# A change to a kernel

A Trainium2 kernel in raw Bass. Each change is traced through the code before it is run; then its result is given, and at the end why.

## The inputs

From the reference program:

~~~python
D_MODEL = 2048
BATCH = 1
SEQ = 512
DEPTH = 1
DEC_BATCH = 8
DEC_SEQ = 4
PAST_LEN = 4096
PAGE_SIZE = 128
D_RNN = D_MODEL // 2
RNN_HEADS = 8
RNN_HEAD_DIM = D_RNN // RNN_HEADS
RNN_CONV_W = 4
LRU_C = 8.0
D_CONV = D_MODEL // 2
CONV_W = 31
N_KEYS = 128
N_EXPERTS = N_KEYS * N_KEYS
PEER_HEADS = 8
PEER_TOPK = 16
D_KEY = 256
D_HALF = D_KEY // 2
PEER_BLOCK = 128
EPS = 1e-6
IN_COLS = 2 * D_RNN + 2 * D_CONV + 2 * D_MODEL
kernel_name = 'hawk_conformer_peer_hybrid_step'
_drawn_inputs = setup_inputs
def setup_inputs(seed: int = 0) -> dict:
    key = jax.random.key(seed)
    ks = jax.random.split(key, 32)
    nrm = jax.random.normal
    f32 = jnp.float32
    u_lam = jax.random.uniform(ks[10], (DEPTH, D_RNN), f32, 0.9, 0.999)
    sig_lam = u_lam ** (1.0 / LRU_C)
    lam = jnp.log(sig_lam) - jnp.log1p(-sig_lam)
    return {
        'x_prompt': nrm(ks[0], (BATCH, SEQ, D_MODEL), f32),
        'x_sample': nrm(ks[1], (DEC_BATCH, DEC_SEQ, D_MODEL), f32),
        'state_rnn_conv': nrm(ks[2], (DEPTH, DEC_BATCH, RNN_CONV_W - 1, D_RNN), f32),
        'state_rnn_h': 0.5 * nrm(ks[3], (DEPTH, DEC_BATCH, D_RNN), f32),
        'state_cm_conv': 0.5 * nrm(ks[4], (DEPTH, DEC_BATCH, CONV_W - 1, D_CONV), f32),
        'g_mix': 1.0 + 0.02 * nrm(ks[5], (DEPTH, D_MODEL), f32),
        'w_in': nrm(ks[6], (DEPTH, D_MODEL, IN_COLS), f32) * D_MODEL ** -0.5,
        'w_rconv': nrm(ks[7], (DEPTH, RNN_CONV_W, D_RNN), f32) * RNN_CONV_W ** -0.5,
        'b_rconv': 0.01 * nrm(ks[8], (DEPTH, D_RNN), f32),
        'w_r': nrm(ks[9], (DEPTH, RNN_HEADS, RNN_HEAD_DIM, RNN_HEAD_DIM), f32) * RNN_HEAD_DIM ** -0.5,
        'b_r': 0.01 * nrm(ks[11], (DEPTH, D_RNN), f32),
        'w_i': nrm(ks[12], (DEPTH, RNN_HEADS, RNN_HEAD_DIM, RNN_HEAD_DIM), f32) * RNN_HEAD_DIM ** -0.5,
        'b_i': 0.01 * nrm(ks[13], (DEPTH, D_RNN), f32),
        'lam': lam,
        'w_a': nrm(ks[14], (DEPTH, D_RNN, D_MODEL), f32) * D_RNN ** -0.5,
        'w_cconv': nrm(ks[15], (DEPTH, CONV_W, D_CONV), f32) * CONV_W ** -0.5,
        'b_cconv': 0.01 * nrm(ks[16], (DEPTH, D_CONV), f32),
        'ln_g': 1.0 + 0.02 * nrm(ks[17], (DEPTH, D_CONV), f32),
        'ln_b': 0.01 * nrm(ks[18], (DEPTH, D_CONV), f32),
        'w_b': nrm(ks[19], (DEPTH, D_CONV, D_MODEL), f32) * D_CONV ** -0.5,
        'w_out': nrm(ks[20], (DEPTH, D_MODEL, D_MODEL), f32) * D_MODEL ** -0.5,
        'g_ffn': 1.0 + 0.02 * nrm(ks[21], (DEPTH, D_MODEL), f32),
        'w_q': nrm(ks[22], (DEPTH, D_MODEL, PEER_HEADS * D_KEY), f32) * D_MODEL ** -0.5,
        'keys1': nrm(ks[23], (DEPTH, PEER_HEADS, N_KEYS, D_HALF), f32) * D_HALF ** -0.5,
        'keys2': nrm(ks[24], (DEPTH, PEER_HEADS, N_KEYS, D_HALF), f32) * D_HALF ** -0.5,
        'u_tab': nrm(ks[25], (DEPTH, N_EXPERTS, D_MODEL), f32) * D_MODEL ** -0.5,
        'v_tab': 0.25 * nrm(ks[26], (DEPTH, N_EXPERTS, D_MODEL), f32),
        'g_final': 1.0 + 0.02 * nrm(ks[27], (D_MODEL,), f32),
    }
def setup_inputs(seed=0):
    import zlib
    import numpy as np
    out = dict(_drawn_inputs(seed))
    spreads = {}
    factors = {'b_r': 21.518,
     'b_i': 8.0,
     'b_cconv': 4.781,
     'ln_g': 4.267,
     'ln_b': 7.125,
     'g_ffn': 3.164,
     'g_final': 7.938}
    for name, (base, spread) in spreads.items():
        noise = np.random.default_rng([zlib.crc32(name.encode()), seed]).standard_normal(out[name].shape)
        drawn = base * np.exp(spread * noise) if base else spread * noise
        out[name] = __import__('jax').numpy.asarray(drawn.astype(out[name].dtype))
    for name, factor in factors.items():
        out[name] = (out[name] * factor).astype(out[name].dtype)
    return out
~~~

## The kernel

This version passes the check below. Parts that the changes do not touch are left out, as marked.

~~~python
import concourse.bass as bass
from concourse import mybir
from contextlib import ExitStack
F32 = mybir.dt.float32
F32R = mybir.dt.float32r
I32 = mybir.dt.int32
U32 = mybir.dt.uint32
ALU = mybir.AluOpType
ACT = mybir.ActivationFunctionType
AX = mybir.AxisListType
P = 128
D = 2048
DC = D // P
CH = 1024
CC = CH // P
TP = 512
NB, NS = 8, 4
TS = NB * NS
# ... lines 19 to 29 left out
HEADS = 8
TOPK = 16
UNITS = 4 * HEADS + 2
SLOTS = 4
EPS = 1e-6
LRU_C = 8.0
LOW = -3.0e38
PAIR = ((0, 1), (2, 3))
NA, NBT = P + TS, 3 * P
COLS = (slice(NBT, T), slice(0, NBT))
WIDTH = (NA, NBT)
TILES = (slice(0, 2), slice(2, 5))
UNITS_A = HEADS + 2
UNITS_B = 3 * HEADS
ROWS_A = UNITS_A * TOPK
SLOTS_U, SLOTS_V = 3, 2
V_LAG = TOPK + 2
# ... lines 47 to 53 stand in the diff
PER_CHUNK = 20 + CW + 4
ARENA_AT = 16512
ARENA = 53072
KP = 8
PIECE = KP * P
R_WR, R_BR, R_BRG, R_BIG, R_LAM = 0, 4, 5, 6, 7
R_WC, R_BC, R_LNG, R_LNB, R_GM = 8, 39, 40, 41, 42
R_SRC, R_SH, R_N = 44, 68, 76
E_RCP, E_CCP, E_HP, E_RCS, E_CCS, E_HS, E_N = 0, 3, 33, 34, 58, 90, 98
def steps_branch(m):
    return 14 + 12 * m, 26 + 12 * m
def steps_out(j):
# ... lines 66 to 71 stand in the diff
    def mark(self, ins):
        ins.then_inc(self.sem, 1)
        self.n += 1
    def link(self, ins, alone=False):
        self.mark(ins)
        self.eng.wait_ge(self.sem, self.base + self.n)
        if alone:
            part(self.eng)
    def before(self, back):
        self.eng.wait_ge(self.sem, self.base + self.n + 1 - back)
    def enter(self, i, per):
        self.start, self.per = self.base + self.n, per
        self.base, self.n = i * per + self.start, 0
    def leave(self, trips):
        assert self.n == self.per, (self.n, self.per)
        self.base, self.n = self.start + trips * self.per, 0
def part(eng):
    eng.nop(nofuse=True)
def hybrid_step(nc, x_prompt, x_sample, state_rnn_conv, state_rnn_h, state_cm_conv, g_mix, w_in,
# ... lines 91 to 100 left out
    u_rows = u_tab.rearrange("l e d -> (l e) d")
    v_rows = v_tab.rearrange("l e d -> (l e) d")
    xs_rows = x_sample.rearrange("b s d -> (b s) d")
    xs_out = y_sample.rearrange("b s d -> (b s) d")
    with ExitStack() as ctx:
        def sb(name, n, dt=F32):
            return ctx.enter_context(nc.sbuf_tensor(name, [P, n], dt))
        def sem(name):
            return ctx.enter_context(nc.semaphore(name))
# ... lines 110 to 156 left out
        u_b = [region(at, D) for at in (o_w + 4 * PIECE, o_w + 6 * PIECE, o_u, 2 * D)]
        v_b = [region(at, D) for at in (o_u + D, o_u + 2 * D, 3 * D, o_2)]
        xfb = [region(at, D) for at in (o_w, o_w + 2 * PIECE, o_h)]
        xf = [xa[:, 0, :], xa[:, 1, :], xfb[0], xfb[1], xfb[2]]
# ... lines 161 to 163 left out
        def xn_tile(u):
            return xna[:, u >> 3, :] if u < UNITS_A else xnb[:, (u - UNITS_A) >> 3, :]
        def xnt(g, k):
            return xnta[:, k, :] if g == 0 else xntb[k // CC][:, k % CC, :]
        def scores(u):
            if HEADS <= u < UNITS_A:
                return sc_s[:, u - HEADS]
            t, h = (3, u) if u < HEADS else divmod(u - UNITS_A, HEADS)
# ... lines 172 to 176 left out
        diag = reg_k.rearrange("p (k m) -> p k m", m=P)
        rows = reg_d[:, 0:CH]
# ... lines 179 to 186 left out
        rg, th, t1, t2, cg = (cut(T) for _ in range(5))
# ... lines 188 to 200 left out
        w_all = cutm(UNITS * TOPK)
        idx_all = cutm(UNITS * TOPK).bitcast(I32)
# ... lines 203 to 206 left out
        ident = sel[:, 0, :]
# ... lines 208 to 210 left out
        sp_a, sp_b, sp_c, sp_d = (small[:, 16 + 8 * j:24 + 8 * j] for j in range(4))
        ssq, rstd, eps = small[:, 48:53], small[:, 56:61], small[:, 64:65]
        mask = small[:, 68:72]
        at2 = [0]
        def cutf(n, dt=None):
            at2[0] += n
            v = reg_g[:, at2[0] - n:at2[0]]
            return v if dt is None else v.bitcast(dt)
        eq = cutf(512)
        scur = eq[:, 0:256].rearrange("p (s k) -> p s k", s=2)
        swork, cwork = eq[:, 256:512].rearrange("p (s k) -> p s k", s=2), eq[:, 256:512]
        cand = cutf(256)
        top = cutf(32).rearrange("p (s k) -> p s k", s=2)
        topi = cutf(32, U32).rearrange("p (s k) -> p s k", s=2)
        topf = cutf(32).rearrange("p (s k) -> p s k", s=2)
        sv, si = cutf(16), cutf(16, U32)
# ... lines 227 to 233 stand in the diff
        assert at2[0] <= 1216
        ps = ctx.enter_context(nc.psum_tensor("ps", [P, 4, 1024], F32))
        halves = [ps[:, j, :].rearrange("p (a n) -> p a n", a=2)[:, :, 0:TH] for j in range(4)]
        def bank(b):
            return ps[:, b // 2, 512 * (b % 2):512 * (b % 2) + 512]
        acc = [ps[:, 2 * j:2 * j + 2, :].rearrange("p a n -> p (a n)") for j in range(2)]
        const_ready = sem("const_ready")
        rows_in, cm_in, keys_in = sem("rows_in"), sem("cm_in"), sem("keys_in")
        x_in = [sem(f"x_in{t}") for t in range(NT)]
        ssq_ready, rms_sqrt, xn_ready = sem("ssq_ready"), sem("rms_sqrt"), sem("xn_ready")
        stagedT, staged_read = sem("stagedT"), sem("staged_read")
        xT_done, xT_act, xT_dve = sem("xT_done"), sem("xT_act"), sem("xT_dve")
        exp_lam, lam_abs, lru_ready = sem("exp_lam"), sem("lam_abs"), sem("lru_ready")
        w_landed = [sem(f"w_landed{s}") for s in range(4)]
        hi_ready = [sem(f"hi_ready{s}") for s in range(4)]
        lo_ready = [sem(f"lo_ready{s}") for s in range(4)]
# ... lines 250 to 264 left out
        ga_done, gb_done, ba_done, bb_done = sem("ga_done"), sem("gb_done"), sem("ba_done"), sem("bb_done")
        sga_ready, sgb_ready = sem("sga_ready"), sem("sgb_ready")
        a_gated, merged_ready = sem("a_gated"), sem("merged_ready")
        out_done = sem("out_done")
        outT_ready = [sem(f"outT_ready{j}") for j in range(2)]
        outX_done = [sem(f"outX_done{j}") for j in range(2)]
        x1_ready = [sem(f"x1_ready{j}") for j in range(2)]
        gffn_in, gfin_in = sem("gffn_in"), sem("gfin_in")
        q_done = sem("q_done")
        qT_ready = [sem(f"qT_ready{j}") for j in range(2)]
        s_done = [sem(f"s_done{j}") for j in range(2)]
        s_read = [sem(f"s_read{j}") for j in range(2)]
        s4_read = [sem(f"s4_read{j}") for j in range(2)]
        sc_zero = sem("sc_zero")
        ua_landed = [sem(f"ua_landed{s}") for s in range(SLOTS_U)]
        va_landed = [sem(f"va_landed{s}") for s in range(SLOTS_V)]
# ... lines 281 to 288 stand in the diff
        out_p, out_a = sem("out_p"), sem("out_a")
        dve_step, pool_step = sem("dve_step"), sem("pool_step")
        pe_counts = [ca_done, cb_done, xr_done, yr_done, igate_done, ga_done, gb_done, ba_done, bb_done,
                     *outX_done, *s_done, *half_used, w_used, out_used, q_used]
        act_counts = [rg_ready, ig_ready, cg_ready, sga_ready, sga_ready, sgb_ready, sgb_ready,
                      *outT_ready, *qT_ready, *s_read]
        dve_counts = [glu_ready, ha_ready, xcv_ready, merged_ready, merged_ready, a_gated, a_gated, w_ready,
                      *x1_ready, *s4_read]
        x1_d = nc.dram_tensor("x1_kept", (P, 3 * D), F32, kind="Internal").ap()
        block = ctx.enter_context(nc.Block())
        @block.sync
        def _(sp):
            for t in range(NT - 1):
                sp.dma_start(xt[:, t, :], x_prompt[0, t * P:(t + 1) * P, :]).then_inc(x_in[t], 16)
            for g in range(4):
                sp.dma_start(xt[g * TS:(g + 1) * TS, NT - 1, :], xs_rows).then_inc(x_in[NT - 1], 16)
            for r, src in [(R_WR, w_rconv[0]), (R_BR, b_rconv), (R_BRG, b_r), (R_BIG, b_i), (R_LAM, lam),
# ... lines 306 to 308 left out
                sp.dma_start(rows[r:r + src.shape[0], :], src).then_inc(rows_in, 16)
            def piece(s, w, half, col, free):
                sp.wait_ge(*free)
                part(sp)
                cols = bass.ds(col, P) if not isinstance(col, int) else slice(col, col + P)
# ... lines 314 to 318 left out
            with sp.Fori(0, CC) as c:
# ... lines 320 to 328 left out
            def columns(w, col, ks, frees, s0=0):
                for n, free in enumerate(frees):
                    sp.wait_ge(*free)
                    part(sp)
                    cols = bass.ds(col, 2 * P) if not isinstance(col, int) else slice(col, col + 2 * P)
# ... lines 334 to 341 left out
            def branch_weights(g, freed):
                branch_pieces(0, g, freed)
                with sp.Fori(1, PAIRS) as i:
                    row, used = i * 2 + (DC * g + 1), i * 8 + 8 * PAIRS * g
                    branch_pieces(i, g, ((w_used, used), (ba_done, row), (w_used, used + 1), (bb_done, row)))
            def out_weights(g, between):
# ... lines 348 to 350 left out
                with sp.Fori(1, PAIRS) as i:
# ... lines 352 to 354 left out
            def query_weights(g):
# ... lines 356 to 358 left out
                with sp.Fori(1, HEADS) as i:
                    used = i * 3 + (3 * HEADS * g + 1)
                    columns(w_q_v, i * 2 * P, 0, ((q_used, used - 2), (q_used, used - 1), (q_used, used),
                                                  (q_done, i + (HEADS * g + 2))))
# ... lines 363 to 377 left out
            branch_weights(1, ((q_used, used - 2), (q_used, used - 1), (q_used, used), (q_done, HEADS + 2)))
# ... lines 379 to 382 left out
            sp.wait_ge(q_done, 2 * HEADS + 2)
            sp.wait_ge(x1_out, 16)
            kept = x1_d.rearrange("p (k t n) -> p k t n", t=3, n=P)
            for t in range(3):
                sp.dma_start(xfb[t].rearrange("p (k n) -> p k n", n=P), kept[:, :, t, :]).then_inc(x1_back, 16)
            sp.dma_start(gfin, g_final.partition_broadcast(P)).then_inc(gfin_in, 16)
            for n, (dst, t) in enumerate(((y_prompt[0, 3 * P:4 * P, :], 0), (xs_out, 1), (y_prompt[0, 0:P, :], 2),
# ... lines 390 to 394 left out
        def _(pool):
# ... lines 396 to 400 left out
            step.link(nc.gpsimd.affine_select(out=ident, in_=ident, compare_op=ALU.not_equal, fill=1.0,
                                              base=0, pattern=[[-1, P]], channel_multiplier=1))
            for g in range(4):
                q = slice(g * TS, (g + 1) * TS)
                step.link(nc.gpsimd.memset(mask[q, g:g + 1], 1.0))
                step.link(nc.gpsimd.tensor_copy(sel[q, 1, 0:TS], ident[q, q]))
# ... lines 407 to 416 left out
            def gather(rows_ap, slot, landed, idx, k):
                part(pool)
                pool.indirect_dma_start(out=slot, out_offset=None, in_=rows_ap,
                                        in_offset=bass.IndirectOffsetOnAxis(ap=idx[:, k:k + 1], axis=0)
                                        ).then_inc(landed, 16)
# ... lines 422 to 427 left out
            pool.wait_ge(xp_ready, 5)
            pool.dma_start(xa[:, 0, :], x_prompt[0, NBT:TP, :]).then_inc(x_again, 16)
            for g in range(4):
                pool.dma_start(xa[g * TS:(g + 1) * TS, 1, :], xs_rows).then_inc(x_again, 16)
            pool.wait_ge(silu_ready, 2 * CC)
            pool.wait_ge(exT_read, 1)
            for p in range(ROWS_A + V_AHEAD):
                if p < ROWS_A:
                    if p % TOPK == 0:
                        pool.wait_ge(routed, p // TOPK + 1)
                    if p >= SLOTS_U:
                        pool.wait_ge(dot_a, p - SLOTS_U + 1)
                    gather(u_rows, u_a[p % SLOTS_U], ua_landed[p % SLOTS_U], idx_all, p)
                v = p - V_AHEAD
                if v >= 0:
# ... lines 443 to 478 stand in the diff
                act.sem_inc(s, 1)
            def high(slots, use):
                for s in slots:
                    act.wait_ge(w_landed[s], use * 16 + 16)
                    nc.scalar.activation(whi[s], wraw[s], ACT.Copy).then_inc(hi_ready[s], 1)
            def sum_squares(t, x, n):
                act.wait_ge(ssq_ready, n * NT + t)
                nc.scalar.activation(junk, x[:, t, :], ACT.Square, accum_out=ssq[:, t:t + 1]).then_inc(ssq_ready, 1)
            def root(n, tiles=slice(0, NT)):
                act.wait_ge(ssq_ready, (2 * NT if n > 1 else 0) + tiles.stop)
                nc.scalar.activation(rstd[:, tiles], ssq[:, tiles], ACT.Sqrt, bias=eps, scale=1.0 / D).then_inc(rms_sqrt, 1)
            act.wait_ge(const_ready, 1)
            for t in range(NT):
                act.wait_ge(x_in[t], 64 if t == NT - 1 else 16)
                sum_squares(t, xt, 0)
            root(1)
            act.wait_ge(stagedT, 1)
            for b in range(2):
                last = nc.scalar.activation(par[:, 4 * b:4 * b + 4, :],
                                            ps[:, 2, 512 * b:512 * b + 4 * R_N].rearrange("p (c r) -> p c r", r=R_N),
                                            ACT.Copy)
            last.then_inc(staged_read, 1)
            act.wait_ge(staged_read, 1)
            for k in range(DC):
                act.wait_ge(xT_done, k + 1)
                nc.scalar.activation(xh[:, k, :], ps[:, k % 4, 0:T], ACT.Copy,
# ... lines 505 to 507 left out
            for n in range(2):
                act.wait_ge(stagedT, 2 + n)
                for b in range(2):
                    c = 4 * n + 2 * b
                    last = nc.scalar.activation(cmT[:, c:c + 2, :],
                                                ps[:, n, 512 * b:512 * b + 480].rearrange("p (c r) -> p c r", r=240),
                                                ACT.Copy)
                last.then_inc(staged_read, 1)
            for s in range(2):
                act.wait_ge(stagedT, 4 + s)
                nc.scalar.activation(keysT[:, s].rearrange("p h k -> p (h k)"), ps[:, 2 + s, :], ACT.Copy).then_inc(staged_read, 1)
# ... lines 519 to 523 left out
            def one(ap, c):
                return ap[:, c:c + 1] if isinstance(c, int) else ap[:, bass.ds(c, 1)]
            def channel_chunk(c, more):
# ... lines 527 to 529 left out
                nc.scalar.activation(xrpad[:, RW - 1:RW - 1 + TH], halves[0][:, 0, :], ACT.Copy)
                nc.scalar.activation(xrpad[:, RW - 1 + TH:RW - 1 + TP], halves[0][:, 1, 0:TP - TH], ACT.Copy)
                nc.scalar.activation(xr_s[:, :, RW - 1:RPAD],
                                     halves[0][:, 1, TP - TH:TH].rearrange("p (b s) -> p b s", s=NS), ACT.Copy)
                nc.scalar.activation(xr_s[:, :, 0:RW - 1],
                                     par[:, c, R_SRC:R_SH].rearrange("p (b j) -> p b j", j=RW - 1),
                                     ACT.Copy).then_inc(xr_padded, 1)
# ... lines 537 to 557 left out
            with act.Fori(0, CC - 1) as c:
# ... lines 559 to 590 left out
            nc.scalar.activation(rows_out[0:E_N, :], ps[0:E_N, 3, :], ACT.Copy).then_inc(exT_read, 1)
# ... lines 592 to 617 left out
            def widen(g, j, src):
                if g == 0:
                    nc.scalar.activation(blockT[j][:, 0:P], src[:, 0:P], ACT.Copy)
                    return nc.scalar.activation(
                        blockT[j][:, P:2 * P].rearrange("p (g t) -> p g t", g=4),
                        src[:, P:NA].unsqueeze(1).to_broadcast([P, 4, TS]), ACT.Copy)
                return nc.scalar.activation(blockT[j], src[:, 0:NBT], ACT.Copy)
# ... lines 625 to 642 left out
            def channels_out(g):
                for k in range(0, DC, 2):
                    act.wait_ge(xT_done, DC * (g + 1) + k + 1)
                    nc.scalar.activation(xnt(g, k), bank(4 + k % 4)[:, 0:WIDTH[g]], ACT.Copy).then_inc(xT_act, 1)
            def head(g, h):
                for j in range(2):
                    act.wait_ge(q_done, HEADS * g + h + 3)
                    act.wait_ge(s_done[j], HEADS * g + h + 1)
                    widen(g, j, bank(4 * (h % 2) + j)).then_inc(qT_ready[j], 1)
                for j in range(2):
                    act.wait_ge(s_done[j], HEADS * g + h + 2)
                    if g == 0:
                        nc.scalar.activation(xp[:, 2 * h + j, NBT:TP], bank(2 + j)[:, 0:P], ACT.Copy).then_inc(s_read[j], 1)
                    else:
                        nc.scalar.activation(xp[:, 2 * h + j, 0:NBT], bank(2 + j)[:, 0:NBT], ACT.Copy).then_inc(s_read[j], 1)
            def stage_scores(u):
                act.wait_ge(routed, u)
                if u < HEADS or u >= UNITS_A:
                    h = u if u < HEADS else HEADS + (u - UNITS_A) % HEADS
# ... lines 662 to 666 left out
                part(act)
                nc.scalar.activation(scur, scores(u), ACT.Copy).then_inc(staged_scores, 1)
            def exponents(u):
                act.wait_ge(top_ready, u + 1)
                nc.scalar.activation(ex16, sv, ACT.Exp, bias=nmax, accum_out=esum).then_inc(exp_ready, 1)
            def gelu_unit(u, dotted, n):
                act.wait_ge(dotted, n)
                act.wait_ge(w_ready, u + 1)
                nc.scalar.activation(gel, dots[u % 2], ACT.Gelu_apprx_tanh).then_inc(gelu_ready, 1)
            def expert_steps(first, end):
                for p in range(first, end):
                    u, k = divmod(p, TOPK)
                    if k == 0 and 0 < u <= UNITS_A:
                        gelu_unit(u - 1, dot_a, p)
                    if k == 3 and u < UNITS_A:
                        stage_scores(u + 1)
# ... lines 683 to 690 stand in the diff
            for j in range(DC):
                out_block(0, j)
            square_rows(0)
            channels_out(0)
            act.wait_ge(out_a, 16 * (6 + NB))
            head(0, 0)
            stage_scores(0)
            head(0, 1)
            exponents(0)
            for h in range(2, HEADS):
                head(0, h)
                expert_steps(*STEPS_Q[h])
            for i in range(PAIRS):
                first, end = steps_branch(i)
                expert_steps(first, first + 4)
                gates(1, i)
                expert_steps(first + 4, end)
            for j in range(DC):
                out_block(1, j)
                expert_steps(*steps_out(j))
            square_rows(1)
            channels_out(1)
            act.wait_ge(x1_out, 16)
            for h in range(HEADS):
                head(1, h)
                expert_steps(*steps_query(h))
            expert_steps(steps_query(HEADS)[0], ROWS_A + V_LAG)
            def final_squares(t):
                act.wait_ge(ssq_ready, 2 * NT + t)
# ... lines 720 to 727 stand in the diff
                gelu_unit(UNITS_A + u, dot_b, u * TOPK + (TOPK + SLOTS))
                if u == TIDY:
                    act.wait_ge(acc_read, 2 * HEADS + 2)
                    act.wait_ge(fold_read, 1)
# ... lines 732 to 739 stand in the diff
        @block.vector
        def _(dve):
            for s in dve_counts:
                dve.sem_inc(s, 1)
            dve.sem_inc(dot_b, SLOTS)
            dve.sem_inc(acc_read, 2)
            step = Steps(dve, dve_step)
            mark, link = step.mark, step.link
            stt, tt, ts_ = nc.vector.scalar_tensor_tensor, nc.vector.tensor_tensor, nc.vector.tensor_scalar
            dve.wait_ge(rms_sqrt, 1)
            link(nc.vector.reciprocal(rstd, rstd))
            for t in range(NT):
                ts_(xt[:, t, :], xt[:, t, :], rstd[:, t:t + 1], None, ALU.mult).then_inc(xn_ready, 1)
            for k in range(DC):
                dve.wait_ge(xT_act, k + 1)
                stt(out=xl[:, k, :], in0=ps[:, k % 4, 0:T],
# ... lines 756 to 759 left out
            stt(out=sp_a, in0=lam_c, scalar=-1.0, in1=lam_c, op0=ALU.mult, op1=ALU.max).then_inc(lam_abs, 1)
            dve.wait_ge(exp_lam, 1)
            link(ts_(sp_c, sp_b, 2.0, None, ALU.add))
# ... lines 763 to 766 left out
            for n in (15, 13, 11, 9, 7, 5, 3):
                link(stt(out=sp_d, in0=sp_d, scalar=1.0 / n, in1=sp_c, op0=ALU.add, op1=ALU.mult))
            link(stt(out=sp_d, in0=sp_d, scalar=1.0, in1=sp_b, op0=ALU.add, op1=ALU.mult))
            link(ts_(sp_a, lam_c, -1.0, 0.0, ALU.mult, ALU.max))
            link(stt(out=sp_d, in0=sp_d, scalar=2.0, in1=sp_a, op0=ALU.mult, op1=ALU.add))
# ... lines 772 to 784 left out
            def short_conv(c):
# ... lines 786 to 790 left out
                link(ts_(xcv[:, 0:n4], xrpad[:, 0:n4], par[:, c, R_WR:R_WR + 1], par[:, c, R_BR:R_BR + 1],
                         ALU.mult, ALU.add))
                for k in range(1, RW):
                    ins = stt(out=xcv[:, 0:n4], in0=xrpad[:, k:k + n4], scalar=par[:, c, R_WR + k:R_WR + k + 1],
                              in1=xcv[:, 0:n4], op0=ALU.mult, op1=ALU.add)
# ... lines 796 to 798 left out
            def recurrence_and_unit(c):
# ... lines 800 to 802 left out
                stt(out=t1, in0=t1, scalar=1.0, in1=th, op0=ALU.add, op1=ALU.mult).then_inc(beta2_ready, 1)
# ... lines 804 to 811 left out
                link(nc.vector.tensor_tensor_scan(out=hh, data0=aa, data1=bb, initial=0.0, op0=ALU.mult, op1=ALU.add))
# ... lines 813 to 831 left out
            def long_conv(c, prod, other, splits=()):
                def tap(k):
                    return par[:, c, R_WC + k:R_WC + k + 1]
                windows = bass.AP(glupad.tensor, gl_s.offset, [list(gl_s.ap[0]), [CPAD, NB], [1, NS], [1, CW]])
# ... lines 836 to 838 left out
                mark(ts_(even, glupad[:, 0:TP], tap(0), par[:, c, R_BC:R_BC + 1], ALU.mult, ALU.add))
                mark(ts_(odd, glupad[:, 1:1 + TP], tap(1), None, ALU.mult))
                mark(tt(products, windows, taps, ALU.mult))
                for k in range(2, CW):
                    run = odd if k % 2 else even
                    step.before(2)
                    mark(stt(out=run, in0=glupad[:, k:k + TP], scalar=tap(k), in1=run, op0=ALU.mult, op1=ALU.add))
                    if k == 2:
                        step.before(2)
                        mark(nc.vector.tensor_reduce(sums, products.rearrange("p b s k -> p (b s) k"), AX.X, ALU.add))
# ... lines 849 to 851 left out
                link(ts_(dc[:, c, TP:T], sums, par[:, c, R_BC:R_BC + 1], None, ALU.add))
                tt(even, even, odd, ALU.add).then_inc(dc_ready, 1)
            short_conv(0)
            recurrence_and_unit(0)
            with dve.Fori(0, CC - 2) as c:
# ... lines 857 to 866 left out
            tt(xp[:, :, COLS[0]], xh_f[:, :, COLS[0]], xl_f[:, :, COLS[0]], ALU.add).then_inc(xp_ready, 1)
            long_conv(CC - 1, reg_d[:, 0:TS * CW], acc31)
            def norm_center(g):
# ... lines 870 to 872 left out
                for c in range(CC):
                    tt(dc[:, c, COLS[g]], dc[:, c, COLS[g]], t1[:, COLS[g]], ALU.add).then_inc(centered, 1)
# ... lines 875 to 879 left out
            def merge(g, m):
# ... lines 881 to 888 left out
                tt(merged[g][:, m, :], ga_, gb_, ALU.add).then_inc(merged_ready, 1)
            norm_center(0)
            for q in range(4):
                k = slice(4 * q, 4 * q + 4)
                tt(xp[:, k, COLS[1]], xh_f[:, k, COLS[1]], xl_f[:, k, COLS[1]], ALU.add).then_inc(xp_ready, 1)
# ... lines 894 to 902 left out
            def add_rows(g, j):
                dve.wait_ge(outX_done[j % 2], CC * g + j // 2 + 2)
                if g == 0:
                    col = xa[:, :, j * P:(j + 1) * P]
                    tt(col, col, bank(2 + j % 2)[:, 0:2 * P].rearrange("p (t n) -> p t n", n=P),
                       ALU.add).then_inc(x1_ready[j % 2], 1)
                else:
                    tt(xp[:, j, 0:NBT], xp[:, j, 0:NBT], bank(2 + j % 2)[:, 0:NBT], ALU.add).then_inc(x1_ready[j % 2], 1)
            def normalise_rows(g):
# ... lines 912 to 914 left out
                for t in range(TILES[g].start, TILES[g].stop):
                    if g == 0:
                        stt(out=xna[:, t, :], in0=xa[:, t, :], scalar=rstd[:, t:t + 1], in1=gffn[0],
                            op0=ALU.mult, op1=ALU.mult).then_inc(xn_ready, 1)
                    else:
                        b = t - 2
                        stt(out=xnb[:, b, :].rearrange("p (k n) -> p k n", n=P), in0=xp[:, :, b * P:(b + 1) * P],
# ... lines 922 to 927 left out
            def fifth_tile(h):
                for j in range(2):
# ... lines 930 to 932 left out
                    stt(out=own, in0=bank(6 + j)[:, 0:P], scalar=mask[:, h // 2:h // 2 + 1], in1=own,
                        op0=ALU.mult, op1=ALU.add).then_inc(s4_read[j], 1)
# ... lines 935 to 941 left out
            def route(u):
# ... lines 943 to 946 left out
                link(tt(cand.rearrange("p (a b) -> p a b", a=TOPK),
                        top[:, 0, :].unsqueeze(2).to_broadcast([P, TOPK, TOPK]),
                        top[:, 1, :].unsqueeze(1).to_broadcast([P, TOPK, TOPK]), ALU.add))
# ... lines 950 to 959 left out
                link(nc.vector.tensor_reduce(ei.rearrange("p s k -> p (s k)"), eq3, AX.X, ALU.add))
                link(stt(out=idx_u[u % 2], in0=ei[:, 0, :], scalar=float(NK), in1=ei[:, 1, :],
                         op0=ALU.mult, op1=ALU.add))
                mark(nc.vector.tensor_copy(idx_all[:, u * TOPK:(u + 1) * TOPK], idx_u[u % 2]))
                dve.wait_ge(exp_ready, u + 1)
                link(nc.vector.reciprocal(ersum, esum))
                ts_(gate[u % 2], ex16, ersum, None, ALU.mult).then_inc(routed, 1)
            def expert_weights(u):
                dve.wait_ge(gelu_ready, u + 1)
                dve.wait_ge(routed, u + 1)
                tt(w_all[:, u * TOPK:(u + 1) * TOPK], gel, gate[u % 2], ALU.mult).then_inc(w_ready, 1)
            def dot_row(p):
                u, s = p // TOPK, p % SLOTS_U
                dve.wait_ge(ua_landed[s], 16 * (p // SLOTS_U + 1))
                stt(out=u_a[s], in0=u_a[s], scalar=1.0, in1=xn_tile(u), op0=ALU.mult, op1=ALU.mult,
                    accum_out=dots[u % 2][:, p % TOPK:p % TOPK + 1]).then_inc(dot_a, 1)
            def value_row(v):
                u, s = v // TOPK, v % SLOTS_V
                dve.wait_ge(va_landed[s], 16 * (v // SLOTS_V + 1))
                dve.wait_ge(w_ready, u + 2)
                if v:
                    dve.wait_ge(v_added, v)
                stt(out=xf[u >> 3], in0=v_a[s], scalar=w_all[:, v:v + 1], in1=xf[u >> 3],
                    op0=ALU.mult, op1=ALU.add).then_inc(v_added, 1)
            def expert_steps(first, end):
                for p in range(first, end):
                    u, k = divmod(p, TOPK)
                    if p < ROWS_A:
                        dot_row(p)
                    if k == 1 and 0 < u <= UNITS_A:
                        expert_weights(u - 1)
                    if k == 3 and u < UNITS_A:
# ... lines 992 to 1015 left out
            merge(1, DC - 2)
            merge(1, DC - 1)
            dve.wait_ge(xb_again, 16 * 3)
            for j in range(DC):
                expert_steps(*steps_out(j))
                add_rows(1, j)
            normalise_rows(1)
            channels_out(1)
            for h in range(HEADS):
                expert_steps(*steps_query(h))
            expert_steps(steps_query(HEADS)[0], ROWS_A + V_LAG)
            dve.wait_ge(fold_done, 1)
            nc.vector.tensor_copy(xf[1][0:TS, :], acc[1][0:TS, :]).then_inc(fold_read, 1)
            def dot(u, k):
                s = k % SLOTS
                dve.wait_ge(ub_landed[s], u * (16 * TOPK // SLOTS) + 16 * (k // SLOTS + 1))
# ... lines 1032 to 1038 stand in the diff
            def normalised(tiles, n):
                dve.wait_ge(rms_sqrt, n)
                link(nc.vector.reciprocal(rstd[:, tiles], rstd[:, tiles]))
                for t in range(tiles.start, tiles.stop):
                    stt(out=xf[t], in0=xf[t], scalar=rstd[:, t:t + 1], in1=gfin,
                        op0=ALU.mult, op1=ALU.mult).then_inc(y_ready, 1)
            dve.wait_ge(x1_back, 48)
            dve.wait_ge(gfin_in, 16)
# ... lines 1047 to 1061 stand in the diff
            for s in pe_counts:
                pe.sem_inc(s, 1)
            pe.sem_inc(v_used, TOPK)
            pe.sem_inc(out_done, 2)
            pe.sem_inc(q_done, 2)
            mm, tr = nc.tensor.matmul, nc.tensor.transpose
            pe.wait_ge(const_ready, 1)
            pe.wait_ge(rows_in, 16 * 12)
            for c in range(CC):
                o = 512 * (c // 4) + R_N * (c % 4)
                last = tr(ps[:, 2, o:o + R_N], rows[0:R_N, c * P:(c + 1) * P], ident[0:R_N, 0:R_N])
            last.then_inc(stagedT, 1)
            def tokens_to_channels_all():
                pe.wait_ge(xn_ready, NT)
                for k in range(DC):
                    if k >= 4:
# ... lines 1078 to 1080 left out
                    for t in range(NT - 1):
                        tr(ps[:, k % 4, t * P:(t + 1) * P], xt[:, t, k * P:(k + 1) * P], ident)
                    tr(ps[:, k % 4, TP:T], xt[0:TS, NT - 1, k * P:(k + 1) * P],
                       ident[0:TS, 0:TS]).then_inc(xT_done, 1)
                pe.wait_ge(xT_act, DC)
                pe.wait_ge(xT_dve, DC)
            def tokens_to_channels(g):
                pe.wait_ge(xn_ready, NT + TILES[g].stop)
                for k in range(DC):
                    if k >= 4:
                        pe.wait_ge(xT_dve if k % 2 else xT_act, DC + CC * g + (k - 4) // 2 + 1)
                    if g == 0:
                        tr(bank(4 + k % 4)[:, 0:P], xna[:, 0, k * P:(k + 1) * P], ident)
                        last = tr(bank(4 + k % 4)[:, P:NA], xna[0:TS, 1, k * P:(k + 1) * P], ident[0:TS, 0:TS])
                    else:
                        for t in range(3):
                            last = tr(bank(4 + k % 4)[:, t * P:(t + 1) * P], xnb[:, t, k * P:(k + 1) * P], ident)
                    last.then_inc(xT_done, 1)
# ... lines 1099 to 1102 left out
            for n in range(2):
                for c in range(4):
                    for a in range(2):
                        o = 512 * (c // 2) + 240 * (c % 2) + 120 * a
                        last = tr(ps[:, n, o:o + 120], cmrows[0:120, a, (4 * n + c) * P:(4 * n + c + 1) * P],
                                  ident[0:120, 0:120])
                last.then_inc(stagedT, 1)
            pe.wait_ge(keys_in, 32)
            for s in range(2):
                for h in range(HEADS):
                    last = tr(ps[:, 2 + s, h * P:(h + 1) * P], krows[:, s, h, :], ident)
                last.then_inc(stagedT, 1)
            pe.wait_ge(staged_read, 2)
            def product3(j, pair, n, ready=None):
                for half, s in enumerate(PAIR[pair]):
                    pe.wait_ge(lo_ready[s], n + 1)
                    for q in range(KP):
# ... lines 1120 to 1123 left out
                        for a in range(2):
                            h = slice(a * TH, (a + 1) * TH)
                            mm(halves[j][:, a, :], hi, xh[:, k, h], start=(k == 0), stop=False)
                            mm(halves[j][:, a, :], hi, xl[:, k, h], start=False, stop=False)
                            last = mm(halves[j][:, a, :], lo, xh[:, k, h], start=False, stop=(k == DC - 1))
                    if half == 0:
                        last.then_inc(half_used[pair], 1)
                return last
            def product_pair(outs, s0, pieces, use, g, rhs, used, ready=None):
                n_k = 4 * pieces
                for s in range(s0, s0 + pieces):
                    pe.wait_ge(w_landed[s], use * 16 + 16)
                    for q in range(4):
# ... lines 1137 to 1139 left out
                        for n in range(2):
                            last = mm(outs[n][:, 0:WIDTH[g]], wide[s][:, q, n * P:(n + 1) * P], rhs(k),
                                      start=(k == 0), stop=(k == n_k - 1))
                    if s < s0 + pieces - 1:
                        last.then_inc(used, 1)
                return last
            xc_s = xcv[:, TP + RW - 1:TP + RW - 1 + NB * RPAD].rearrange("p (b j) -> p b j", j=RPAD)[:, :, 0:NS]
            with pe.Fori(0, CC) as c:
# ... lines 1148 to 1156 left out
                for s, (read, done) in enumerate(((xr_padded, rgate_done), (yg_ready, igate_done))):
                    pe.wait_ge(read, c + 1)
                    mm(ps[:, s, 0:TP], gw[:, s, :], xcv[:, 0:TP], start=True, stop=True)
                    mm(ps[:, s, TP:T].rearrange("p (b s) -> p b s", s=NS), gw[:, s, :], xc_s,
# ... lines 1161 to 1192 left out
            def norm_mean(g):
                for c in range(CC):
                    last = mm(bank(3)[:, 0:WIDTH[g]], ones, dc[:, c, COLS[g]], start=(c == 0), stop=(c == CC - 1))
                last.then_inc(mean_done, 1)
            def norm_squares(g):
                sqb = (th, t2)
                for c in range(CC):
                    pe.wait_ge(sq_ready, g * CC + c + 1)
                    last = mm(bank(3)[:, 0:WIDTH[g]], ones, sqb[c % 2][:, COLS[g]], start=(c == 0), stop=(c == CC - 1))
                    last.then_inc(sq_used, 1)
# ... lines 1203 to 1210 left out
            for c in range(CC):
                last = tr(ps[0:E_N, 3, c * P:(c + 1) * P], ex[:, c, :], ident)
            last.then_inc(exT_done, 1)
# ... lines 1214 to 1235 left out
            with pe.Fori(3, PAIRS) as i:
                branch_pair(0, i)
            def back_to_tokens(g, j):
                pe.wait_ge(outT_ready[j % 2], CC * g + j // 2 + 2)
                pe.wait_ge(x1_ready[j % 2], CC * g + j // 2 + 1)
                for t in range(2 + g):
                    last = tr(bank(2 + j % 2)[:, t * P:(t + 1) * P], blockT[j % 2][:, t * P:(t + 1) * P], ident)
                last.then_inc(outX_done[j % 2], 1)
            def score(g, h, j):
# ... lines 1245 to 1247 left out
                for t in range(2 + g):
                    out = bank(6 + j)[:, 0:P] if g == 0 and t == 1 else bank(2 + j)[:, t * P:(t + 1) * P]
                    last = mm(out, blockT[j][:, t * P:(t + 1) * P], keysT[:, j, h, :], start=True, stop=True)
                last.then_inc(s_done[j], 1)
            def second_half(g):
# ... lines 1253 to 1266 left out
                for h in range(HEADS):
# ... lines 1268 to 1271 left out
                    product_pair((bank(n), bank(n + 1)), 0, 4, USES_CC + USES_G * g + 4 * PAIRS + h, g,
                                 xnt_of(g), q_used).then_inc(q_done, 1)
                    if h:
                        score(g, h - 1, 0)
                        score(g, h - 1, 1)
                score(g, HEADS - 1, 0)
                score(g, HEADS - 1, 1)
                for j in range(2):
                    pe.wait_ge(s4_read[j], HEADS + 1)
                    pe.wait_ge(s_read[j], HEADS * (g + 1) + 1)
                    pe.wait_ge(qT_ready[j], HEADS * (g + 1) + 1)
            second_half(0)
            pe.wait_ge(xp_ready, 5)
            with pe.Fori(0, DC // 2) as i:
                branch_pair(1, i)
            second_half(1)
            pe.wait_ge(v_added, ROWS_A)
            for b in range(4):
                last = mm(acc[1][0:TS, b * 512:(b + 1) * 512], sel[:, 1, 0:TS], xf[1][:, b * 512:(b + 1) * 512],
# ... lines 1291 to 1308 stand in the diff
_OUTS = [(1, TP, D), (NB, NS, D), (1, 1, RW - 1, CH), (1, 1, CH), (1, 1, CW - 1, CH),
         (1, NB, RW - 1, CH), (1, NB, CH), (1, NB, CW - 1, CH)]
def kernel(**inputs):
    import numpy as _np
    import concourse.bacc as _bacc
    from concourse.bass_utils import run_bass_kernel_spmd as _run
    nc = _bacc.Bacc("TRN2", target_bir_lowering=False, num_devices=1)
    arrays, args = {}, []
    for name in _INS:
        a = _np.ascontiguousarray(inputs[name])
        arrays[f"in_{name}_dram"] = a
        args.append(nc.dram_tensor(f"in_{name}_dram", a.shape, mybir.dt.from_np(a.dtype), kind="ExternalInput").ap())
    for i, shape in enumerate(_OUTS):
        args.append(nc.dram_tensor(f"out_{i}_dram", shape, F32, kind="ExternalOutput").ap())
    hybrid_step(nc, *args)
    r = _run(nc, [arrays], core_ids=[0])
    return tuple(r.results[0][f"out_{i}_dram"] for i in range(len(_OUTS)))
~~~

## The check

Each version is built for the chip and then run in the instruction-level simulator with its race detector on. The run must end, and the outputs must be finite and agree with the reference within bounds. A version can fail by a data race, a semaphore race, a deadlock, NaN or inf, wrong values, a read of memory that it has not written, or a refusal by the build. The simulator fills memory that was never written with NaN and refuses most reads of bytes that still belong to an earlier tile.

## Change 1, to the kernel above

~~~diff
--- before.py
+++ after.py
@@ -47,7 +47,8 @@
 V_AHEAD = V_LAG + 1
 TIDY = 19
 STEPS_Q = {2: (0, 0), 3: (0, 4), 4: (4, 8), 5: (8, 10), 6: (10, 12), 7: (12, 14)}
-LEAD = 2
+LEAD = 1
+SHARED = tuple(k for k in range(TOPK) if k % 3 == 2)
 USES_CC = 2 * CC
 USES_G = 3 * DC // 2 + DC // 2 + HEADS
 PAIRS = DC // 2
@@ -66,6 +67,7 @@
     return 110 + 2 * j, 112 + 2 * j
 def steps_query(h):
     return 142 + 4 * h, 146 + 4 * h
+PE_ROWS = (tuple(range(TOPK)), tuple(k for k in range(TOPK) if k not in SHARED))
 class Steps:
     def __init__(self, eng, sem):
         self.eng, self.sem, self.base, self.n = eng, sem, 0, 0
@@ -227,7 +229,6 @@
         ab = cutf(32, U32).rearrange("p (s k) -> p s k", s=2)
         abf, ei = cutf(32), cutf(32).rearrange("p (s k) -> p s k", s=2)
         idx_u = [cutf(16, I32) for _ in range(2)]
-        idx_v = [cutf(16, I32) for _ in range(2)]
         dots = [cutf(16) for _ in range(2)]
         gate = [cutf(16) for _ in range(2)]
         gel, ex16, nmax, esum, ersum = cutf(16), cutf(16), cutf(1), cutf(1), cutf(1)
@@ -281,8 +282,9 @@
         ub_landed = [sem(f"ub_landed{s}") for s in range(SLOTS)]
         vb_landed = [sem(f"vb_landed{s}") for s in range(SLOTS)]
         dot_a, v_added, fold_done, fold_read = sem("dot_a"), sem("v_added"), sem("fold_done"), sem("fold_read")
+        end_added = sem("end_added")
         staged_scores, top_ready, exp_ready = sem("staged_scores"), sem("top_ready"), sem("exp_ready")
-        routed, idx_copied = sem("routed"), sem("idx_copied")
+        routed = sem("routed")
         dot_b, gelu_ready, w_ready = sem("dot_b"), sem("gelu_ready"), sem("w_ready")
         diag_ready, v_used, acc_read = sem("diag_ready"), sem("v_used"), sem("acc_read")
         y_ready = sem("y_ready")
@@ -443,36 +445,32 @@
                     if v >= SLOTS_V:
                         pool.wait_ge(v_added, v - SLOTS_V + 1)
                     gather(v_rows, v_a[v % SLOTS_V], va_landed[v % SLOTS_V], idx_all, v)
-            def u_row(u, parity, k):
-                s = k % SLOTS
+            def u_row(u, k):
+                s, e = k % SLOTS, ROWS_A + u * TOPK + k
                 pool.wait_ge(dot_b, u * TOPK + (k + 1))
-                gather(u_rows, u_b[s], ub_landed[s], idx_u[parity], k)
-            def v_row(v, parity, k):
-                s = k % SLOTS
-                pool.wait_ge(v_used, v * TOPK + (k - SLOTS + 1 + TOPK))
-                gather(v_rows, v_b[s], vb_landed[s], idx_v[parity], k)
-            def v_indices(v, parity):
-                nc.gpsimd.tensor_copy(idx_v[parity], idx_all[:, bass.ds(v * TOPK + ROWS_A, TOPK)]).then_inc(idx_copied, 1)
-                pool.wait_ge(idx_copied, v + 1)
+                gather(u_rows, u_b[s], ub_landed[s], idx_all, e)
+            def v_row(v, k):
+                s, e = k % SLOTS, ROWS_A + v * TOPK + k
+                if v < UNITS_B - 1 or k < SLOTS:
+                    pool.wait_ge(v_used, v * TOPK + (k - SLOTS + 1 + TOPK))
+                else:
+                    shared = sum(1 for n in SHARED if n <= k - SLOTS)
+                    pool.wait_ge(v_used, v * TOPK + (k - SLOTS + 1 - shared + TOPK))
+                    pool.wait_ge(end_added, shared)
+                gather(v_rows, v_b[s], vb_landed[s], idx_all, e)
             pool.wait_ge(dot_a, ROWS_A)
-            for u in range(LEAD):
+            pool.wait_ge(routed, UNITS_A + 1)
+            for k in range(TOPK):
+                u_row(0, k)
+            pool.wait_ge(v_added, ROWS_A)
+            pool.wait_ge(q_done, 2 * HEADS + 2)
+            for u in range(1, UNITS_B):
                 pool.wait_ge(routed, UNITS_A + u + 1)
                 for k in range(TOPK):
-                    u_row(u, u, k)
-            pool.wait_ge(v_added, ROWS_A)
-            pool.wait_ge(q_done, 2 * HEADS + 2)
-            with pool.Fori(0, (UNITS_B - LEAD) // 2) as i:
-                for n in range(2):
-                    u = i * 2 + (LEAD + n)
-                    pool.wait_ge(routed, u + (UNITS_A + 1))
-                    v_indices(i * 2 + n, n)
-                    for k in range(TOPK):
-                        u_row(u, n, k)
-                        v_row(i * 2 + n, n, k)
-            for v in range(UNITS_B - LEAD, UNITS_B):
-                v_indices(v, v % 2)
-                for k in range(TOPK):
-                    v_row(v, v % 2, k)
+                    u_row(u, k)
+                    v_row(u - 1, k)
+            for k in range(TOPK):
+                v_row(UNITS_B - 1, k)
         @block.scalar
         def _(act):
             for s in act_counts:
@@ -683,8 +681,8 @@
                         exponents(u + 1)
             def diagonals(v):
                 act.wait_ge(w_ready, UNITS_A + v + 2)
-                for k in range(TOPK):
-                    act.wait_ge(v_used, v * TOPK + (k + 1))
+                for n, k in enumerate(PE_ROWS[v == UNITS_B - 1]):
+                    act.wait_ge(v_used, v * TOPK + (n + 1))
                     part(act)
                     nc.scalar.activation(diag[:, k, :], ident, ACT.Copy,
                                          scale=w_all[:, ROWS_A + v * TOPK + k:ROWS_A + v * TOPK + k + 1]).then_inc(diag_ready, 1)
@@ -720,8 +718,6 @@
                 nc.scalar.activation(xp[:, :, 0:P], xf[t].rearrange("p (k n) -> p k n", n=P), ACT.Square,
                                      accum_out=ssq[:, t:t + 1]).then_inc(ssq_ready, 1)
             for u in range(UNITS_B):
-                if u >= LEAD:
-                    diagonals(u - LEAD)
                 if u < UNITS_B - 1:
                     stage_scores(UNITS_A + u + 1)
                     exponents(UNITS_A + u + 1)
@@ -732,8 +728,7 @@
                     for t in range(NT - 1):
                         final_squares(t)
                     root(4, slice(0, NT - 1))
-            diagonals(UNITS_B - 2)
-            diagonals(UNITS_B - 1)
+                diagonals(u)
             act.wait_ge(acc_read, UNITS_B + 2)
             final_squares(NT - 1)
             root(5, slice(NT - 1, NT))
@@ -1032,7 +1027,7 @@
                 stt(out=u_b[s], in0=u_b[s], scalar=1.0, in1=xn_tile(UNITS_A + u), op0=ALU.mult,
                     op1=ALU.mult, accum_out=dots[u % 2][:, k:k + 1]).then_inc(dot_b, 1)
             def add_unit(v):
-                dve.wait_ge(v_used, v * TOPK + 2 * TOPK)
+                dve.wait_ge(v_used, v * TOPK + TOPK + len(PE_ROWS[v == UNITS_B - 1]))
                 dve.wait_ge(acc_read, v + 2)
                 tile_v = xfb[v >> 3]
                 tt(tile_v, tile_v, acc[v % 2], ALU.add).then_inc(acc_read, 1)
@@ -1047,15 +1042,28 @@
             for u in range(UNITS_B):
                 for k in range(TOPK):
                     dot(u, k)
+                    if k == 1 and u:
+                        expert_weights(UNITS_A + u - 1)
                     if k == 3 and u < UNITS_B - 1:
                         route(UNITS_A + u + 1)
-                expert_weights(UNITS_A + u)
-                if u >= LEAD:
-                    add_unit(u - LEAD)
+                    if k == 5 and u > LEAD:
+                        add_unit(u - LEAD - 1)
                 if u == TIDY + 1:
                     normalised(slice(0, NT - 1), 4)
-            for v in range(UNITS_B - LEAD, UNITS_B):
-                add_unit(v)
+            last = UNITS_B - 1
+            expert_weights(UNITS_A + last)
+            add_unit(last - 1)
+            dve.wait_ge(acc_read, last + 2)
+            dve.wait_ge(w_ready, UNITS_A + UNITS_B + 1)
+            for n, k in enumerate(SHARED):
+                s, e = k % SLOTS, ROWS_A + last * TOPK + k
+                dve.wait_ge(vb_landed[s], last * (16 * TOPK // SLOTS) + 16 * (k // SLOTS + 1))
+                if n:
+                    dve.wait_ge(end_added, n)
+                stt(out=xfb[2], in0=v_b[s], scalar=w_all[:, e:e + 1], in1=xfb[2],
+                    op0=ALU.mult, op1=ALU.add).then_inc(end_added, 1)
+            dve.wait_ge(end_added, len(SHARED))
+            add_unit(last)
             normalised(slice(NT - 1, NT), 5)
         @block.tensor
         def _(pe):
@@ -1291,18 +1299,21 @@
                           start=True, stop=True)
             last.then_inc(fold_done, 1)
             pe.wait_ge(fold_read, 1)
-            with pe.Fori(0, UNITS_B // 2) as i:
+            def value_rows(v, n, rows):
+                pe.wait_ge(acc_read, v + 1)
+                for m, k in enumerate(rows):
+                    s = k % SLOTS
+                    pe.wait_ge(diag_ready, v * TOPK + (m + 1))
+                    pe.wait_ge(vb_landed[s], v * (16 * TOPK // SLOTS) + 16 * (k // SLOTS + 1))
+                    for b in range(4):
+                        last = mm(acc[n][:, b * 512:(b + 1) * 512], diag[:, k, :],
+                                  v_b[s][:, b * 512:(b + 1) * 512], start=(m == 0), stop=(m == len(rows) - 1))
+                    last.then_inc(v_used, 1)
+            with pe.Fori(0, UNITS_B // 2 - 1) as i:
                 for n in range(2):
-                    v = i * 2 + n
-                    pe.wait_ge(acc_read, v + 1)
-                    for k in range(TOPK):
-                        s = k % SLOTS
-                        pe.wait_ge(diag_ready, v * TOPK + (k + 1))
-                        pe.wait_ge(vb_landed[s], v * (16 * TOPK // SLOTS) + 16 * (k // SLOTS + 1))
-                        for b in range(4):
-                            last = mm(acc[n][:, b * 512:(b + 1) * 512], diag[:, k, :],
-                                      v_b[s][:, b * 512:(b + 1) * 512], start=(k == 0), stop=(k == TOPK - 1))
-                        last.then_inc(v_used, 1)
+                    value_rows(i * 2 + n, n, PE_ROWS[0])
+            value_rows(UNITS_B - 2, 0, PE_ROWS[0])
+            value_rows(UNITS_B - 1, 1, PE_ROWS[1])
 _INS = ['x_prompt', 'x_sample', 'state_rnn_conv', 'state_rnn_h', 'state_cm_conv', 'g_mix', 'w_in',
         'w_rconv', 'b_rconv', 'w_r', 'b_r', 'w_i', 'b_i', 'lam', 'w_a', 'w_cconv', 'b_cconv', 'ln_g',
         'ln_b', 'w_b', 'w_out', 'g_ffn', 'w_q', 'keys1', 'keys2', 'u_tab', 'v_tab', 'g_final']
~~~

### Trace

1. The hunks in order.
   - `LEAD` goes from 2 to 1. `SHARED` is (2, 5, 8, 11, 14). `PE_ROWS[0]` is 0..15, and `PE_ROWS[1]` is (0,1,3,4,6,7,9,10,12,13,15), eleven rows.
   - `idx_v` and `idx_copied` go; `end_added` is new.
   - Pool's loop is unrolled, gathers index `idx_all` directly, and `v_row` gets a special wait for the last unit.
   - ACT's `diagonals` walks `PE_ROWS`, and is called at the end of each unit.
   - DVE's `add_unit` waits for a shorter last unit; `expert_weights` moves into the next unit's dots, `add_unit` moves from the end of a unit to k = 5 of the same unit's dots, and five rows of the last unit are added by DVE into `xfb[2]`.
   - PE's loop is split, with the last unit multiplying eleven rows.

2. Gathers from `idx_all`. Is the index column complete when Pool reads it? `mark(nc.vector.tensor_copy(idx_all[...], idx_u[u % 2]))` increments `dve_step`; `link(nc.vector.reciprocal(ersum, esum))` then waits for every mark so far, and only afterwards does the `ts_` that raises `routed` issue. Pool waits `routed >= UNITS_A + u + 1`, and one more increment is seeded nowhere in `dve_counts`. For u = 0 that is 11, which `route(10)` raises as the eleventh. `v_row(u - 1)` uses an earlier unit. Closed by that link.

3. U slots. `dot_b` is seeded with 4. `u_row(0,0)` waits 1, and `u_row(1,0)` waits 17 = 4 + 13, which is dot (0,12), the previous user of slot 0. The last, (23,15), waits 384 = 4 + 380, dot (23,11). Correct.

4. V slots. `v_used` is seeded with 16. `v_row(0,0)` waits 13, already met. For (10,5) the wait is 160 + 2 + 16 = 178, meaning rows through (10,1) are used, and row 1 held slot 1. In the last unit k = 4 has `shared` 0 and waits 368 + 1 + 16 = 385, PE's row 0. At k = 6, `shared` is 1: `v_used >= 368 + 3 - 1 + 16 = 386` and `end_added >= 1`, so row 2 was read by DVE. At k = 15, `shared` is 4 (2, 5, 8, 11): 368 + 12 - 4 + 16 = 392, eight PE rows, and `end_added >= 4` covers row 11. Each slot is freed by its true reader.

5. Could the new order deadlock? In unit w, DVE does dots 0 and 1, weights of w-1, `route` at k = 3, then `add_unit(w - 2)` at k = 5. The latter needs all PE rows of w-2. Their gathers are issued in Pool's iteration w-1, ahead of any `u_row(w, ...)`. Their diagonals come at the end of ACT's iteration w-2, which needs `w_ready` for w-2, raised in DVE's unit w-1. PE's `acc_read >= v + 1` for v = w-2 asks for adds through w-4, made in unit w-2. ACT's `TIDY` wait of 18 needs adds 0..15; unit 17 makes the last of them. No cycle appears.

6. The last unit on DVE. `acc_read >= 25` is 2 + 23 adds, so unit 22's add has landed in `xfb[2]`. `w_ready >= 35` is 1 seeded plus 34 units. Each shared row waits for its landing and for the previous `end_added`. `add_unit(23)` then waits `v_used >= 368 + 16 + 11 = 395`, and PE's total is 16 + 368 + 11 = 395. Accumulator bank groups are safe: PE starts the group at m = 0 and waits `acc_read >= 24`, adds 0..21, before reusing `acc[1]`.

7. The diagonals. ACT writes `diag[:, k, :]` after `act.wait_ge(v_used, v * TOPK + (n + 1))`. Does that wait cover the earlier PE read of the same k? PE row (v-1, k) raises `v_used` to 16 + (v-1)*16 + k + 1 = v*16 + k + 1. For v up to 22, n = k, so the wait is exact: v = 1, k = 0 waits 17; v = 22, k = 15 waits 368. For v = 23, n lags k. The list gives n = 2 with k = 3: the wait is 371, rows (22,0..2), while freeing `diag[3]` takes 372. At n = 8, k = 12 the wait is 377, row (22,8), where 381 is needed. At n = 10, k = 15 it is 379, row (22,10), where 384 is needed.

8. Can another wait supply the missing order? `diagonals(23)` first waits `w_ready >= 35`, raised by `expert_weights(33)`, which follows dot (23,15). That dot needs `u_row(23,15)`, which Pool issues after `v_row(22,14)`. The latter waited `v_used >= 352 + 11 + 16 = 379`, rows through (22,10). So `diag[3]`, `diag[4]` and on through `diag[10]` are in fact free when ACT arrives. The question narrows to `diag[12]`, `diag[13]` and `diag[15]`.

9. For those three, rows (22,12), (22,13) and (22,15) must be finished. DVE's `add_unit(22)`, which waits for all of unit 22, comes after `expert_weights(33)`, so it does not stand before ACT's writes. `add_unit(21)`, at k = 5 of unit 23, covers only unit 21. `gelu_unit` waits on `dot_b` and `w_ready` only. `part(act)` is a nop, and no wait on PE follows from it. PE's own waits for row (22,12) are `diag_ready >= 365` and the landing of `v_row(22,12)`; neither holds ACT back. Pool's issue of that gather says nothing of when it lands: the Trainium skill's DMA page says completion is known only from the completion semaphore, and that two DMAs on one queue are not ordered.

10. The consequence is an ACT write of SBUF `diag[:, 12, :]` for unit 23 that nothing orders against PE's weight or moving read of the same bytes for unit 22. The same goes for 13 and 15. The Trainium skill's overview says the engines run in parallel and meet only through semaphores. The values could come out right if PE runs early enough, but the order is absent on every schedule.

11. Ranking. The last unit's `diag` reuse is the only fault found; the slot, accumulator and landing counts close. It is an unordered write after read between ACT and PE, which a race detector should report before the outputs are compared. The forecast is a data race, with wrong values as the less likely appearance.

Verdict before the run: it fails with a data race (chance of passing: 6 in 100).

### Result

The version failed with a data race.

~~~text
RaceCondition: Single-core race (core 0)
WRITE(region45_94) without proper synchronization with prior op READ(region45_94) which is PE instruction #7528, but this WRITE is only synchronized with PE instructions through #7520.
Prior Instruction I-17307 :  PE Matmult out=[dt.float32@ps_set+1536:[[4096, 128], [1, 512]]] in=[dt.float32@region35_84_set+1536:[[2048, 128], [1, 512]], dt.float32@region45_94_set+1536:[[2048, 128], [1, 128]]] start_tensor_calc=False stop_tensor_calc=False tile_size=(128, 128) tile_position=(0, 0)  update:S[v_used]++1
Current Instruction I-8626 : ACT Activation out=[dt.float32@region45_94_set+1536:[[2048, 128], [1, 128]]] in=[dt.float32@region49_98_set+1088:[[2448, 128], [1, 128]], 0, dt.float32@region49_98_set+540:[[2448, 128], [1, 1]], 0] func=ActivationFunctionType.Copy  update:S[diag_ready]++1
~~~

## Trying a fix

Steps 7 to 9 found this. Offset 1536 of `region45_94` is `diag[:, 12, :]`; PE #7528 is the last matmul of row (22,12), and #7520 fits (22,10). In `diagonals`, `n + 1` must become `k + 1`, because the preceding unit used all sixteen rows.

~~~diff
--- before.py
+++ after.py
@@ -682,6 +682,6 @@
             def diagonals(v):
                 act.wait_ge(w_ready, UNITS_A + v + 2)
-                for n, k in enumerate(PE_ROWS[v == UNITS_B - 1]):
-                    act.wait_ge(v_used, v * TOPK + (n + 1))
+                for k in PE_ROWS[v == UNITS_B - 1]:
+                    act.wait_ge(v_used, v * TOPK + (k + 1))
                     part(act)
                     nc.scalar.activation(diag[:, k, :], ident, ACT.Copy,
~~~

For unit 23 the waits at `k` = 12, 13 and 15 become 381, 382 and 384, each covering the old reader of its column. All sixteen rows of unit 22 can finish without a diagonal of unit 23, so no deadlock is added. Earlier units keep their counts. The remaining risk is a hidden fault in the last unit's DVE adds or landings, whose printed counts close. Chance of passing: 92 in 100.

The patched version passed the check.

The pass confirms that exact per-block waits remove the reported race and expose no second fault under this check; the patched version was not run on a chip. The patch cures the fault, adds only the needed order and keeps the whole change. "`n + 1` must become `k + 1`" is too strong: one wait for 384 before unit 23's loop would also do, with more order.

## Why change 1 failed

A wait on `v_used` frees a `diag` block only if its count includes the last PE row that read that block. The rule comes from the code's counts and the message. Before the change every unit walked all sixteen rows, so position and row number were equal and each wait was exact.

A chip could be harmed. The Trainium skill's overview calls unsynchronised concurrent access to one memory a real hazard, and PE could read unit 23's scale for a unit 22 row. Timing decides whether it does (not run).

The trace in hindsight. The forecast was right, and for the right cause. Steps 7 to 9 decide the verdict and hold; they rest on printed lines. Step 9's finding that no DMA landing or other wait orders the pair is confirmed by the message for `diag[:, 12, :]`. The patched version keeps the slot, accumulator and `end_added` counts of steps 3, 4 and 6, so those closures stand under this check, as does step 5's finding of no cycle. The calls that raise `routed` to 11 in step 2 and parts of `route` and `stage_scores` behind step 5 are left out of the print.

To carry over. When a loop over all rows becomes a loop over a subset, check for each buffer it reuses that the waits before the write cover that buffer's last reader. Count that reader in the numbering of the trip that made the read, here all sixteen rows of unit 22, and not by the position within the shortened trip. Start at the first trip where position and row number differ.
